# A change to a kernel

A Trainium2 kernel in Tile. Each change is traced through the code before it is run; then its result is given, and at the end why.

## The inputs

From the reference program:

~~~python
D_MODEL = 1024
BATCH = 1
SEQ = 256
DEPTH = 2
N_A_LAYERS = DEPTH // 2
N_B_LAYERS = DEPTH - N_A_LAYERS
N_DENSE_FFN = (DEPTH + 1) // 2
N_MOE_FFN = DEPTH // 2
RMS_EPS = 1e-6
ROPE_THETA = 500000.0
NEG_INF = -1e30
MLA_HEADS = 16
MLA_NOPE_DIM = 64
MLA_ROPE_DIM = 32
MLA_V_DIM = 64
MLA_Q_LORA = 384
MLA_KV_LORA = 256
MLA_QK_DIM = MLA_NOPE_DIM + MLA_ROPE_DIM
MLA_DOWN_DIM = MLA_Q_LORA + MLA_KV_LORA + MLA_ROPE_DIM
Q_BLOCK = 128
DSW_BRANCHES = ((128, 1), (512, 4), (2048, 16))
N_BR = len(DSW_BRANCHES)
DSW_HEADS = 16
DSW_HEAD_DIM = 64
DSW_ROT_DIM = DSW_HEAD_DIM // 4
DSW_WIDTH = DSW_HEADS * DSW_HEAD_DIM
DSW_BLOCK = 128
FFN_DIM = 2816
N_EXPERTS = 8
TOP_K = 2
EXPERT_DIM = 3584
kernel_name = "yoco_mla_dilated_moe_trunk"
_drawn_inputs = setup_inputs
def setup_inputs(seed: int = 0) -> dict:
    key = jax.random.key(seed)
    ks = iter(jax.random.split(key, 32))
    def w(shape, fan_in):
        return jax.random.normal(next(ks), shape, jnp.float32) * (fan_in ** -0.5)
    def gain(shape):
        return 1.0 + 0.05 * jax.random.normal(next(ks), shape, jnp.float32)
    x = jax.random.normal(next(ks), (BATCH, SEQ, D_MODEL), jnp.float32)
    offs = jax.random.randint(next(ks), (BATCH, 1), 0, 8192, dtype=jnp.int32)
    positions = offs + jnp.arange(SEQ, dtype=jnp.int32)[None, :]
    return {
        "x": x,
        "positions": positions,
        "norm_attn": gain((DEPTH, D_MODEL)),
        "norm_ffn": gain((DEPTH, D_MODEL)),
        "mla_w_down": w((N_A_LAYERS, D_MODEL, MLA_DOWN_DIM), D_MODEL),
        "mla_q_norm": gain((N_A_LAYERS, MLA_Q_LORA)),
        "mla_w_uq": w((N_A_LAYERS, MLA_Q_LORA, MLA_HEADS * MLA_QK_DIM), MLA_Q_LORA),
        "mla_kv_norm": gain((N_A_LAYERS, MLA_KV_LORA)),
        "mla_w_ukv": w((N_A_LAYERS, MLA_KV_LORA, MLA_HEADS * (MLA_NOPE_DIM + MLA_V_DIM)), MLA_KV_LORA),
        "mla_w_o": w((N_A_LAYERS, MLA_HEADS * MLA_V_DIM, D_MODEL), MLA_HEADS * MLA_V_DIM),
        "dsw_kv_norm": gain((D_MODEL,)),
        "dsw_w_kv": w((D_MODEL, 2 * N_BR * DSW_WIDTH), D_MODEL),
        "dsw_w_q": w((N_B_LAYERS, D_MODEL, N_BR * DSW_WIDTH), D_MODEL),
        "dsw_w_o": w((N_B_LAYERS, DSW_WIDTH, D_MODEL), DSW_WIDTH),
        "ffn_w_gate": w((N_DENSE_FFN, D_MODEL, FFN_DIM), D_MODEL),
        "ffn_w_up": w((N_DENSE_FFN, D_MODEL, FFN_DIM), D_MODEL),
        "ffn_w_down": w((N_DENSE_FFN, FFN_DIM, D_MODEL), FFN_DIM),
        "moe_router": w((N_MOE_FFN, D_MODEL, N_EXPERTS), D_MODEL),
        "moe_w_gate": w((N_MOE_FFN, N_EXPERTS, D_MODEL, EXPERT_DIM), D_MODEL),
        "moe_w_up": w((N_MOE_FFN, N_EXPERTS, D_MODEL, EXPERT_DIM), D_MODEL),
        "moe_w_down": w((N_MOE_FFN, N_EXPERTS, EXPERT_DIM, D_MODEL), EXPERT_DIM),
        "final_norm": gain((D_MODEL,)),
    }
def setup_inputs(seed=0):
    import zlib
    import numpy as np
    out = dict(_drawn_inputs(seed))
    spreads = {}
    factors = {}
    for name, (base, spread) in spreads.items():
        noise = np.random.default_rng([zlib.crc32(name.encode()), seed]).standard_normal(out[name].shape)
        drawn = base * np.exp(spread * noise) if base else spread * noise
        out[name] = __import__('jax').numpy.asarray(drawn.astype(out[name].dtype))
    for name, factor in factors.items():
        out[name] = (out[name] * factor).astype(out[name].dtype)
    return out
~~~

## The kernel

This version passes the check below. Parts that the changes do not touch are left out, as marked.

~~~python
import math
from collections import deque
from contextlib import ExitStack
import numpy as np
import concourse.bass as bass
import concourse.bacc as bacc
import concourse.tile as tile
from concourse import mybir
F32 = mybir.dt.float32
F32R = mybir.dt.float32r
BF16 = mybir.dt.bfloat16
I32 = mybir.dt.int32
AF = mybir.ActivationFunctionType
OP = mybir.AluOpType
AX = mybir.AxisListType
PSUM = bass.MemoryType.PSUM
P = 128
T = 256
NT = T // P
D = 1024
KD = D // P
# ... lines 22 to 32 left out
NE, ED = 8, 3584
EC = ED // 512
C_ID = 0
# ... lines 36 to 40 left out
HALVES = (slice(0, 512), slice(512, 1024))
def _constants():
# ... lines 43 to 48 left out
    for tt in range(NT):
# ... lines 50 to 59 left out
    e = np.arange(NE)
    c[:, C_TIE:C_TIE + 64] = np.where(e[None] < e[:, None], 0.0, np.finfo(np.float32).tiny).reshape(1, 64)
    for j, (half, groups) in enumerate(((ROPE // 2, (0, ROPE // 2)), (ROT // 2, (0,)))):
        f = np.power(np.float32(THETA), -np.arange(half, dtype=np.float32) * np.float32(1.0 / half))
        for s in range(0, P, 64):
            for g in groups:
# ... lines 66 to 68 left out
RS, PS = 2048, 1024
# ... lines 70 to 72 left out
class Stream:
    def __init__(self, nc):
        self.nc = nc
        self.tiles, self.pieces = [], []
# ... lines 77 to 82 left out
    def add(self, src, ks, n):
        i = len(self.tiles)
        self.tiles.append((src, sum(ks) * n))
        at = 0
        for k in ks:
            self.pieces.append((i, at, k, n))
            at += k * n
        self.left[i] = len(ks)
    def add_whole(self, src):
        self.whole.append(len(self.tiles))
        self.tiles.append((src, RS))
# ... lines 94 to 96 left out
    def give_back(self, i):
        self.free.append(self.raw.pop(i)[1])
        self.load()
    def add_raw(self, pool, n, tag="raw"):
        self.free.extend([(pool, tag)] * n)
# ... lines 102 to 110 left out
    def split(self):
        if self.n_split >= len(self.pieces):
            return False
        i, at, k, n = self.pieces[self.n_split]
# ... lines 115 to 120 left out
        self.nc.scalar.copy(wh[:, :s], t[:, at:at + s])
        self.nc.vector.tensor_sub(wl[:, :s], t[:, at:at + s], wh[:, :s].bitcast(F32))
        self.ready.append((wh, wl))
        self.n_split += 1
        self.left[i] -= 1
        if not self.left[i]:
            del self.raw[i]
            self.free.append(pool)
            self.load()
        return True
    def take(self):
        self.n_taken += 1
        while self.n_split < self.n_taken + HL - 2 and self.split():
            pass
        _, _, k, n = self.pieces[self.n_taken - 1]
        wh, wl = self.ready.popleft()
        return wh[:, :k * n].rearrange("p (k n) -> p k n", k=k), wl[:, :k * n].rearrange("p (k n) -> p k n", k=k), k
def rest_of_experts(nc, tc, a, h, parts, over, psum, sb, late, xt, ident):
    V, A, PE = nc.vector, nc.scalar, nc.tensor
    x = sb.tile([P, NT, D], F32, name="x")
    V.tensor_add(x, *parts[:2])
    V.tensor_add(x, x, parts[2])
    xT = sb.tile([P, KD, T], F32, name="xT")
    for tt in range(NT):
        for j in range(2):
            b = psum.tile([P, 512], F32, name="b4", tag="b4")
            for k in range(4):
                PE.transpose(b[:, k * P:(k + 1) * P], x[:, tt, (4 * j + k) * P:(4 * j + k + 1) * P], ident)
            V.tensor_copy(xT[:, 4 * j:4 * j + 4, tt * P:(tt + 1) * P], b.rearrange("p (k t) -> p k t", k=4))
    for e in range(NE):
        with tc.For_i(0, EC) as c:
            w = {}
            for nm in ("moe_gate", "moe_up", "moe_down"):
                src = a[nm][e, bass.ds(c, 1)].rearrange("c t p n -> p (c t) n")
                at = {"moe_gate": [(late, "raw")] * 2, "moe_up": [(xt, "xah"), (xt, "xal")]}.get(nm, [(sb, "d0"), (sb, "d1")])
                w[nm] = [pl.tile([P, RS], F32, name="raw", tag=tag) for pl, tag in at]
                for t in range(2):
                    nc.sync.dma_start(w[nm][t], src[:, t])
            for tt in range(NT):
                ps = []
                for i, nm in enumerate(("moe_gate", "moe_up")):
                    b = psum.tile([P, 512], F32, name=f"b{i}", tag=f"b{i}")
                    for k in range(KD):
                        PE.matmul(b, xT[:, k, tt * P:(tt + 1) * P], w[nm][k // 4][:, k % 4 * 512:k % 4 * 512 + 512],
                                  start=k == 0, stop=k == KD - 1)
                    ps.append(b)
                sg = sb.tile([P, 512], F32, name="sg")
                A.activation(sg, ps[0], AF.Silu)
                V.tensor_mul(sg, ps[1], sg)
                b = psum.tile([P, 512], F32, name="b2", tag="b2")
                for k in range(4):
                    PE.transpose(b[:, k * P:(k + 1) * P], sg[:, k * P:(k + 1) * P], ident)
                hT = sb.tile([P, 512], F32, name="hT")
                A.copy(hT, b)
                for n in range(2):
                    b = psum.tile([P, 512], F32, name="b3", tag="b3")
                    for k in range(4):
                        PE.matmul(b, hT[:, k * P:(k + 1) * P], w["moe_down"][n][:, k * 512:(k + 1) * 512],
                                  start=k == 0, stop=k == 3)
                    y = h[:, tt, n * 512:(n + 1) * 512]
                    V.scalar_tensor_tensor(y, b, over[:, tt, e:e + 1], y, op0=OP.mult, op1=OP.add)
def build(nc, tc, ctx, a, out):
    def pool(stack, name, bufs=1, space=None):
        kw = {} if space is None else {"space": space}
        return stack.enter_context(tc.tile_pool(name=name, bufs=bufs, reuse_waits="tile", **kw))
    const = pool(ctx, "const")
    psum = pool(ctx, "psum", 1, PSUM)
    state = pool(ctx, "state")
    gains = pool(ctx, "gains")
    tiny = pool(ctx, "tiny", 3)
    V, A, G, PE = nc.vector, nc.scalar, nc.gpsimd, nc.tensor
    S = Stream(nc)
    def add_tiles(w, n):
        per, m = w.shape[2] // n, PS // n
        for t in range(w.shape[0]):
            S.add(w[t], [min(m, per - i) for i in range(0, per, m)], n)
    w = a["w_down_q"]
    for i in range(2):
        S.add(w[0, :, i * 2 * QL:(i + 1) * 2 * QL], [2], QL)
    add_tiles(w[1:], QL)
    add_tiles(a["w_down_kv"], 288)
    for g in range(4):
        add_tiles(a["w_uq"][g:g + 1], 384)
        add_tiles(a["w_ukv"][g:g + 1], 512)
    add_tiles(a["mla_wo"], D)
    t = 0
    for n in FCH:
        for w in ("ffn_gate", "ffn_up"):
            add_tiles(a[w][t:t + KD * n // RS], n)
        t += KD * n // RS
    add_tiles(a["ffn_down"], D)
    for g in range(8):
        for w in ("dsw_k", "dsw_q", "dsw_v"):
            add_tiles(a[w][g], 384)
    add_tiles(a["dsw_wo"], D)
    order = [(e, c) for e in range(NE) for c in range(EC)]
# ... lines 217 to 225 stand in the diff
    S.halves = pool(ctx, "halves", HL)
    late = pool(ctx, "raw_late", 2)
    xt_pool = pool(ctx, "xt", 1)
    mla = ExitStack()
    mw = pool(mla, "mla_work")
    h = state.tile([P, NT, D], F32, name="h")
    xs = a["x"].rearrange("(t p) d -> p t d", p=P)
    cst = const.tile([P, C_N], F32, name="cst")
    def gain(name, pl=None, tag=None):
        src = a["gain_" + name]
        t = gains.tile([P, D], F32, name="gain") if pl is None else pl.tile([P, src.shape[0]], F32, name=tag or "gain_" + name)
        n = src.shape[0]
        nc.sync.dma_start(t[:, :n], bass.AP(tensor=src.tensor, offset=src.offset, ap=[[0, P], [1, n]]))
        return t
    nc.sync.dma_start(h[:, 0], xs[:, 0])
    nc.sync.dma_start(cst[:, :P], a["cst"][:, :P])
    gT = mw.tile([P, KD], F32, name="gT")
    nc.sync.dma_start(gT, a["gains_T"][:, :KD])
    gT2 = const.tile([P, 2, KD], F32, name="gT2")
    S.add_raw(raw, 2)
    nc.sync.dma_start(h[:, 1], xs[:, 1])
    nc.sync.dma_start(cst[:, P:], a["cst"][:, P:])
    S.add_raw(raw, 1)
    def positions(j, work):
        t = work.tile([P, T], I32, name="pos")
        src = a["positions"]
        nc.sync.dma_start(t, bass.AP(tensor=src.tensor, offset=src.offset + j * T, ap=[[0, P], [1, T]]))
        return t
    pos = positions(0, mw)
    nc.sync.dma_start(gT2.rearrange("p g k -> p (g k)"), a["gains_T"][:, KD:])
    S.add_raw(raw, RAW - 3)
    rt = const.tile([P, KD, 2 * NE], F32R, name="rt")
    ident = cst[:, C_ID:C_ID + P]
    iota = cst[:, C_IOTA:C_IOTA + P]
    half = const.tile([P, 2], F32, name="half")
    V.memset(half, -0.5)
    def bank(i, w=512):
        return psum.tile([P, 512], F32, name=f"b{i}", tag=f"b{i}")
    def mm3(o, xh, xl, wh, wl, start, stop):
        PE.matmul(o, xl, wh, start=start, stop=False)
        PE.matmul(o, xh, wh, start=False, stop=False)
        PE.matmul(o, xh, wl, start=False, stop=stop)
    def split_to(hi, lo, src):
        return A.copy(hi, src), V.tensor_sub(lo, src, hi.bitcast(F32))
    def rms(src, n, junk, eps):
        ssq = tiny.tile([P, 1], F32, name="ssq")
        A.activation(junk, src, AF.Square, accum_out=ssq)
        ms = tiny.tile([P, 1], F32, name="ms")
        V.tensor_scalar(ms, ssq, 1.0 / n, eps, op0=OP.mult, op1=OP.add)
        r = tiny.tile([P, 1], F32, name="r")
        G.tensor_tensor(r, ms, half[:, :1], op=OP.pow)
        return r
    def scaled(o, src, r, g):
        V.scalar_tensor_tensor(o, src, r, g, op0=OP.mult, op1=OP.mult)
    def to_halves(x, hi, lo, tt, classes=1):
# ... lines 281 to 286 left out
        return split_to(hi, lo, x)
    def to_T(src, xh, xl, tt, banks):
        for j, b in enumerate(banks):
            for k in range(4):
                PE.transpose(b[:, k * P:(k + 1) * P], src[:, (4 * j + k) * P:(4 * j + k + 1) * P], ident)
            ks = slice(4 * j, 4 * j + 4)
            to_halves(b.rearrange("p (k t) -> p k t", k=4), xh[:, ks], xl[:, ks], tt)
    def mean(ssq):
        ms = tiny.tile([P, 1], F32, name="ms")
        V.scalar_tensor_tensor(ms, ssq[:, :1], EPS, ssq[:, 1:], op0=OP.add, op1=OP.add)
        return ms
    def root(ms):
        r = tiny.tile([P, 1], F32, name="r")
        G.tensor_tensor(r, ms, half[:, :1], op=OP.pow)
        return r
    def square_of_h(tt, n, junk, ssq):
        A.activation(junk, h[:, tt, HALVES[n]], AF.Square, scale=1.0 / 32, accum_out=ssq[:, n:n + 1])
    def mean_of_h(tt, junks):
        ssq = tiny.tile([P, 2], F32, name="ssq2")
        for n, junk in enumerate(junks):
            square_of_h(tt, n, junk, ssq)
        return mean(ssq)
    def rms_of_h(tt, junk):
        return root(mean_of_h(tt, [junk[:, cols] for cols in HALVES]))
    def norm_T(g, dst, banks):
        with tc.high_priority():
            xn = xt_pool.tile([P, NT, D], F32, name="xn", tag="o")
            for tt in range(NT):
                r = rms_of_h(tt, xn[:, tt])
                for cols in HALVES:
                    scaled(xn[:, tt, cols], h[:, tt, cols], r, g[:, cols])
                to_T(xn[:, tt], *dst, tt, [bank(b) for b in banks[tt]])
    def gained_T(gains, banks, classes=1):
        x = xt_pool.tile([P, NT, KD, P], F32, name="xn", tag="o")
        parts = []
        with tc.high_priority():
            for tt in range(NT):
                for j, b in enumerate(banks[tt]):
                    b = bank(b)
                    for k in range(4):
                        PE.transpose(b[:, k * P:(k + 1) * P], h[:, tt, (4 * j + k) * P:(4 * j + k + 1) * P], ident)
                    parts.append((tt, slice(4 * j, 4 * j + 4), b.rearrange("p (k t) -> p k t", k=4)))
        after = ()
        for g, dst in gains:
            with ExitStack() as order:
                if after:
                    for i in after:
                        order.enter_context(tc.issue_after(i.ins))
                else:
                    order.enter_context(tc.high_priority())
                for tt, ks, b in parts:
                    V.tensor_mul(x[:, tt, ks], b, g[:, ks, None].to_broadcast([P, 4, P]))
                    after = to_halves(x[:, tt, ks], *(d[:, ks] for d in dst), tt, classes)
    def xt(name):
        return tuple(xt_pool.tile([P, KD, T], F32R, name=f"{name}{s}", tag=f"xa{s}") for s in "hl")
# ... lines 342 to 345 left out
    def proj(outs, xh, xl, kk, n, step=None, of=natural):
        c = 0
        while c < kk:
            wh, wl, k = S.take()
            for tt in range(NT):
                for i in range(k):
                    mm3(outs[tt][:, :n], of(xh, c + i, tt), of(xl, c + i, tt), wh[:, i], wl[:, i], c + i == 0, c + i == kk - 1)
# ... lines 353 to 355 left out
    def proj_T(banks, xh, xl, kk, n, step=None, taken=()):
        c, m = 0, n // P
        taken = deque(taken)
        while c < kk:
            wh, wl, k = taken.popleft() if taken else S.take()
            for j in range(m):
                o = banks[j // 2][:, j % 2 * T:j % 2 * T + T]
                cols = slice(j * P, (j + 1) * P)
                for i in range(k):
                    first = c + i == 0 and j % 2 == 0
                    last = c + i == kk - 1 and j in (m - 1, j | 1)
                    PE.matmul(o, wh[:, i, cols], xl[:, c + i], start=first, stop=False)
                    PE.matmul(o, wh[:, i, cols], xh[:, c + i], start=False, stop=False)
                    PE.matmul(o, wl[:, i, cols], xh[:, c + i], start=False, stop=last)
# ... lines 370 to 372 left out
    def out_proj(oh, ol, kk, banks, tail, step):
        ws = []
        for c in range(kk):
            step(c)
            wh, wl, _ = S.take()
            ws.append((c, wh, wl))
            if c < kk - tail:
                out_mm(oh, ol, kk, banks, ws, range(NT))
                ws = []
        for tt in range(NT):
            for n in range(2):
                out_mm(oh, ol, kk, banks, ws, [tt], [n])
                with tc.high_priority():
                    V.tensor_add(h[:, tt, n * 512:(n + 1) * 512], banks[tt][n], h[:, tt, n * 512:(n + 1) * 512])
    def out_mm(oh, ol, kk, banks, ws, tts, ns=range(2)):
        for c, wh, wl in ws:
            for tt in tts:
                for n in ns:
                    mm3(banks[tt][n], oh[:, c, tt * P:(tt + 1) * P], ol[:, c, tt * P:(tt + 1) * P],
                        wh[:, 0, n * 512:(n + 1) * 512], wl[:, 0, n * 512:(n + 1) * 512], c == 0, c == kk - 1)
    bg = deque()
    def run(n=1):
        while bg and n > 0:
            bg.popleft()()
            n -= 1
    def swapped(o, src):
        for r in range(0, P, 32):
            A.copy(o[r:r + 32], src[r ^ 32:(r ^ 32) + 32])
    zero = mw.tile([P, 512], BF16, name="zero")
    V.memset(zero, 0.0)
    b = bank(7)
    for _ in range(WARM):
# ... lines 405 to 408 left out
    for tt in range(NT):
        ms = mean_of_h(tt, [bank(2), bank(3)])
        eps0.append(mw.tile([P, 1], F32, name=f"eps{tt}"))
        V.tensor_scalar(eps0[tt], ms, EPS, None, op0=OP.mult)
        r0.append(root(ms))
    g_lora = gain("lora", mw)
    causal = mw.tile([P, T], F32, name="causal")
    nc.sync.dma_start(causal, a["masks"][:, :T])
    def angles(j, pos, co, si, work):
# ... lines 418 to 421 left out
        V.tensor_scalar(ang, ang, cst[:, C_FREQ + j:C_FREQ + j + 1], None, op0=OP.mult)
        V.tensor_scalar(ki, ang, 1.0 / (2 * math.pi), None, op0=OP.mult)
        V.tensor_copy(kf, ki)
        for part in (6.28125, 1.93500518798828125e-3, 3.01991598195675e-07):
            V.scalar_tensor_tensor(ang, kf, -part, ang, op0=OP.mult, op1=OP.add)
        V.tensor_scalar(ang, ang, 3.1415925, -3.1415925, op0=OP.min, op1=OP.max)
        V.tensor_scalar(co, ang, -1.0, None, op0=OP.mult)
        V.tensor_max(co, co, ang)
        V.tensor_scalar(co, co, -1.0, math.pi / 2, op0=OP.mult, op1=OP.add)
        A.activation(si, ang, AF.Sin)
        A.activation(co, co, AF.Sin)
# ... lines 433 to 463 left out
    for tt in range(NT):
        later.append(lora(bkv[tt][:, :KVL], KVL, g_lora[:, QL:QL + KVL], ckvT, bank(4 + tt), tt))
        src = bkv[tt][:, KVL:KVL + ROPE].rearrange("p (s d) -> p s d", s=2)
        for at in (0, 64 + ROPE // 2):
# ... lines 468 to 476 left out
        for rows, dst in zip((slice(0, 64), slice(64, P)), dsts):
# ... lines 478 to 480 left out
        for tt in range(NT):
# ... lines 482 to 489 left out
    oTh, oTl = (mw.tile([P, KD, T], F32R, name=f"oT{s}") for s in "hl")
# ... lines 491 to 493 left out
        V.tensor_tensor_reduce(pt, src, mask, scale=-scale, scalar=1e30, op0=OP.add, op1=OP.min, accum_out=neg)
        A.activation(pt, pt, AF.Exp, bias=neg, scale=-1.0, accum_out=sm)
# ... lines 496 to 565 left out
        for tt in range(NT):
# ... lines 567 to 586 left out
    fT = tuple(fw.tile([P, FK, T], F32R, name=f"fT{s}") for s in "hl")
    turns = gains.tile([P, D], F32, name="gain")
# ... lines 589 to 591 left out
    for n in FCH:
        for i in range(2):
# ... lines 594 to 598 left out
            if not i:
                sg = []
                for j, t in enumerate(b):
                    sg.append(fw.tile([P, 512], F32, name=f"sg{j}"))
                    A.activation(sg[j], t, AF.Silu)
        hb = []
        for j, t in enumerate(b):
            hb.append(fw.tile([P, 512], F32, name=f"hb{j}", bufs=2))
# ... lines 607 to 619 left out
    xq = tuple(late.tile([P, RS], F32R, name="raw").rearrange("p (k t) -> p k t", k=KD) for _ in "hl")
    masks = dx.tile([P, NT * DK], F32, name="masks")
    nc.sync.dma_start(masks, a["masks"][:, T:])
    router = dx.tile([P, KD, NE], F32, name="router")
# ... lines 624 to 628 left out
    for tt in range(NT):
        rs.append(dx.tile([P, P], F32, name=f"rs{tt}"))
        r = root(mean_of_h(tt, [bank(6), bank(7)]))
        V.tensor_copy(rs[tt], r.to_broadcast([P, P]))
    def factors():
        b = bank(3)
        for tt in range(NT):
            PE.matmul(b[:, :T].rearrange("p (c i) -> p c i", c=4)[..., tt * 32:tt * 32 + 32], rs[tt],
                      ident.rearrange("p (i c) -> p c i", c=4), start=True, stop=True)
        row = dx.tile([P, T], F32, name="row")
# ... lines 639 to 641 left out
        for tt in range(NT):
            PE.transpose(b[:, T + tt * P:T + (tt + 1) * P], row[:, tt * P:(tt + 1) * P], ident)
        V.tensor_copy(rcol, b[:, T:].rearrange("p (t n) -> p t n", t=NT)[:, :, 0])
    bg.append(factors)
    bg.append(lambda: split_to(rt[:, :, :NE], rt[:, :, NE:], router))
    dw = pool(dsw, "dsw_attn")
    oT = xt_pool.tile([P, KD, T], F32, name="oT1", tag="o")
    dsw_scale = 1.0 / math.sqrt(HD)
    rot = [0, 3]
    def rb():
        rot[0] ^= 1
        return bank(3 + rot[0])
    def next4():
        rot[1] = (rot[1] + 1) % 4
        return bank((0, 1, 2, 5)[rot[1]])
    def turned(nm, b0, b1):
        t = dw.tile([P, NBR, T], F32, name=f"d{nm}T", bufs=2)
        u = dw.tile([P, NBR, T], F32, name="dsw", bufs=2)
        parts = ((slice(0, 2), b0.rearrange("p (j t) -> p j t", j=2)), (slice(2, 3), b1[:, None, :T]))
        for js, b in parts:
# ... lines 662 to 665 left out
        hi, lo = (dw.tile([P, T], F32R, name=f"d{nm}T{x}", bufs=2) for x in "hl")
        split_to(hi, lo, t[:, 0])
        return t, hi, lo
    def dsw_pair(g):
        c = {"pt": {}, "pT": {}}
        qT, kT, v = qTs[g], kTs[g], vs[g]
        def scores(qt):
            def go():
                b = [bank(3), bank(4)] if g == 7 and qt else [bank(6), bank(7)]
                q = slice(qt * P, (qt + 1) * P)
                for n, (i, j) in enumerate(((2, 1), (1, 1), (1, 2))):
                    for s in range(2):
                        rows = slice(64 * s, 64 * s + 64)
                        PE.matmul(b[s][:, :T], qT[i][rows, q], kT[j][rows], start=n == 0, stop=n == 2)
                for j in range(2):
                    cls = slice(qt * P + 64 * j, qt * P + 64 * j + 64)
                    for br, at in ((1, T + 64 * j), (2, T + 64 - 64 * j)):
                        for s in range(2):
                            rows = slice(64 * s, 64 * s + 64)
                            PE.matmul(b[s][64 * j:64 * j + 64, at:at + 64], qT[0][rows, br, cls], kT[0][rows, br, cls],
                                      start=True, stop=True)
                neg = dw.tile([P, 2], F32, name="neg", bufs=4)
                sm = dw.tile([P, 2], F32, name="sm", bufs=4)
                for s in range(2):
                    pt = dw.tile([P, DK], F32, name="dpt", bufs=6)
                    softmax(pt, b[s][:, :DK], masks[:, qt * DK:(qt + 1) * DK], dsw_scale, neg[:, s:s + 1], sm[:, s:s + 1])
                    c["pt"][qt, s] = pt
                rc = dw.tile([P, 2], F32, name="rc", bufs=4)
                V.reciprocal(rc, sm)
                for s in range(2):
                    pt = c["pt"][qt, s]
                    V.tensor_scalar(pt, pt, rc[:, s:s + 1], None, op0=OP.mult)
            return go
        def trans(qt, s):
            def go():
                if s not in c["pT"]:
                    c["pT"][s] = dw.tile([P, 3, NT, P], F32, name="dpT", bufs=3)
                b = rb()
                for i in range(3):
                    PE.transpose(b[:, i * P:(i + 1) * P], c["pt"][qt, s][:, i * P:(i + 1) * P], ident)
                (A.copy if s else V.tensor_copy)(c["pT"][s][:, :, qt], b[:, :DK].rearrange("p (k q) -> p k q", k=3))
            return go
        def av():
            b = rb()
            rows = [slice(64 * s, 64 * s + 64) for s in range(2)]
            pT = c["pT"]
            for kt in range(NT):
                for s in range(2):
                    PE.matmul(b[rows[s], :T], v[:, kt, 0, s], pT[s][:, kt].rearrange("p a q -> p (a q)"), start=kt == 0, stop=False)
            for k in range(4):
                for s in range(2):
                    PE.matmul(b[rows[s], 64 * k:64 * k + 64], v[:, k // 2, 1 + k % 2, s], pT[s][:, 2, k // 2, rows[k % 2]],
                              start=False, stop=k == 3)
            A.copy(oT[:, g].rearrange("p (i c) -> p c i", c=4), b[:, :T].rearrange("p (c i) -> p c i", c=4))
        return [scores(0), scores(1), trans(0, 0), trans(0, 1), trans(1, 0), trans(1, 1), av]
    qTs, kTs, vs = {}, {}, {}
    for g in range(8):
        for nm, x, dsts in (("k", xkv, kTs), ("q", xq, qTs)):
            b = [next4(), next4()]
            proj_T(b, *x, KD, 384, run)
            dsts[g] = turned(nm, *b)
        b = [next4(), next4()]
        proj(b, *xkv, KD, 384, run)
        vs[g] = dw.tile([P, NT, 3, 2, HD], F32, name="dv", bufs=2)
        for tt in range(NT):
            t, f = vs[g][:, tt], b[tt][:, :384].rearrange("p (b s d) -> p b s d", b=NBR, s=2)
            r = rcol[:, tt:tt + 1]
            V.tensor_scalar(t[:64, :2], f[:64, :2], r[:64], None, op0=OP.mult)
            V.tensor_scalar(t[64:, ::2], f[64:, :2], r[64:], None, op0=OP.mult)
            A.activation(t[64:, 1], f[:64, 2], AF.Copy, scale=r[:64])
            A.activation(t[:64, 2], f[64:, 2], AF.Copy, scale=r[64:])
        bg.extend(dsw_pair(g))
    S.add_raw(late, 2)
    oTh, oTl = xt("oT")
    def step(c):
        if c >= last:
            run(99)
        split_to(oTh[:, c], oTl[:, c], oT[:, c])
        run(2)
    out_proj(oTh, oTl, KD, [[bank(0), bank(1)], [bank(2), bank(5)]], KD - last, step)
    dsw.close()
    moe = ExitStack()
    g_ffn1 = gain("ffn1")
    ms = pool(moe, "moe_state")
    work = ExitStack()
    S.add_raw(pool(work, "raw_more", RAW_MORE[1]), RAW_MORE[1])
    mo = pool(work, "moe_work")
    for x in "hl":
        S.add_raw(xt_pool, 1, f"xa{x}")
    comb = ms.tile([P, NT, NE], F32, name="comb")
    over = ms.tile([P, NT, NE], F32, name="over")
    posx = ms.tile([P, NT, NE], F32, name="posx")
    most = ms.tile([P, 1], I32, name="most")
    early = mo.tile([P, 2 * P], F32, name="early", tag="msg")
    trib, oneb = (early[:, i * 64:(i + 1) * 64].bitcast(BF16) for i in range(2))
    V.tensor_scalar(trib, iota, cst[:, C_ROW:C_ROW + 1], None, op0=OP.is_gt)
    V.memset(oneb, 1.0)
    identb = ms.tile([P, P], BF16, name="identb")
    V.tensor_copy(identb, ident)
    rw = pool(work, "route")
    tie = cst[:, C_TIE:C_TIE + 64].rearrange("p (e j) -> p e j", e=NE)
    xnT = tuple([pl.tile([P, 4, T], F32R, name=f"x{t}{s}") for pl, t in ((mo, "g"), (ms, "p"))] for s in "hl")
    xr = xt_pool.tile([P, NT, D], F32, name="xr", tag="o")
    lg = rw.tile([P, NT, NE], F32, name="lg")
    sel = rw.tile([P, NT, NE], F32, name="sel")
    selb = rw.tile([P, NT, NE], BF16, name="selb")
    urgent = tc.high_priority()
    urgent.__enter__()
    for tt in range(NT):
        r = rms_of_h(tt, xr[:, tt])
        for cols in HALVES:
            scaled(xr[:, tt, cols], h[:, tt, cols], r, g_ffn1[:, cols])
    for tt in range(NT):
        for j in range(2):
            to_T(xr[:, tt, j * 512:(j + 1) * 512], xnT[0][j], xnT[1][j], tt, [bank(((3, 4), (6, 7))[tt][j])])
        b = bank((5, 3)[tt])
        for k in range(KD):
            for i in range(2):
                PE.matmul(b[:, :2 * NE], of_halves(xnT[1 - i], k, tt), rt[:, k], start=k + i == 0, stop=k + i == KD)
        V.tensor_reduce(lg[:, tt], b[:, :2 * NE].rearrange("p (s e) -> p e s", s=2), axis=AX.X, op=OP.add)
        gt = early[:, P + tt * 64:P + tt * 64 + 64].rearrange("p (e j) -> p e j", e=NE)
        rank = rw.tile([P, NE], F32, name="rank")
        lj = lg[:, tt][:, None, :].to_broadcast([P, NE, NE])
        le = lg[:, tt][:, :, None].to_broadcast([P, NE, NE])
        V.tensor_sub(gt, lj, le)
        V.tensor_tensor(gt, gt, tie, op=OP.is_ge)
        V.tensor_reduce(rank, gt, axis=AX.X, op=OP.add)
        V.tensor_scalar(selb[:, tt], rank, 1.5, None, op0=OP.is_lt)
        V.tensor_scalar(sel[:, tt], rank, 1.5, None, op0=OP.is_lt)
    b = bank(4)
    PE.matmul(b[:, 0:NE], trib, selb[:, 0], start=True, stop=True)
    PE.matmul(b[:, NE:2 * NE], trib, selb[:, 1], start=True, stop=False)
    PE.matmul(b[:, NE:2 * NE], oneb, selb[:, 0], start=False, stop=True)
    PE.matmul(b[:, 2 * NE:3 * NE], oneb, selb[:, 0], start=True, stop=False)
    PE.matmul(b[:, 2 * NE:3 * NE], oneb, selb[:, 1], start=False, stop=True)
    V.scalar_tensor_tensor(posx, b[:, :2 * NE].rearrange("p (t e) -> p t e", t=NT), 1.0, sel, op0=OP.add, op1=OP.mult)
    V.tensor_scalar(posx, posx, -1.0, None, op0=OP.add)
    more = ms.tile([P, NE], I32, name="more")
    mf = rw.tile([P, NE], F32, name="mf")
    V.tensor_scalar(mf, b[:, 2 * NE:3 * NE], 64.5, None, op0=OP.is_gt)
    V.scalar_tensor_tensor(more, b[:, 2 * NE:3 * NE], 96.5, mf, op0=OP.is_gt, op1=OP.add)
    mf = rw.tile([P, 1], F32, name="mf1")
    V.tensor_reduce(mf, b[:, 2 * NE:3 * NE], axis=AX.X, op=OP.max)
    V.tensor_copy(most, mf)
    urgent.__exit__(None, None, None)
    def weights_of_experts():
        m1 = rw.tile([P, NT], F32, name="m1")
        V.tensor_reduce(m1, lg, axis=AX.X, op=OP.max)
        ex = rw.tile([P, NT, NE], F32, name="ex")
        V.tensor_sub(ex, lg, m1[:, :, None].to_broadcast([P, NT, NE]))
        A.activation(ex, ex, AF.Exp)
        V.tensor_mul(ex, ex, sel)
        den = rw.tile([P, NT], F32, name="den")
        V.tensor_reduce(den, ex, axis=AX.X, op=OP.add)
        V.reciprocal(den, den)
        V.tensor_mul(comb, ex, den[:, :, None].to_broadcast([P, NT, NE]))
        V.tensor_scalar(over, posx, P - 0.5, None, op0=OP.is_gt)
        V.tensor_mul(over, over, comb)
    xg, ohT = {}, {}
    def slots(e, dt=BF16, tag="oh"):
        oh = mo.tile([P, NT * P], dt, name="oh", tag=tag).rearrange("p (t s) -> p t s", t=NT)
        for tt in range(NT):
# ... lines 828 to 848 stand in the diff
            parts.extend(ms.tile([P, NT, D], BF16, name=f"xp{s}") for s in "hl")
            parts.append(xr.rearrange("p t d -> p (t d)").bitcast(BF16).rearrange("p (t d s) -> p t d s", t=NT, s=2)[..., 1])
        x = xr[:, tt, HALVES[n]]
        for t in parts[:2]:
            A.copy(t[:, tt, HALVES[n]], x)
            V.tensor_sub(x, x, t[:, tt, HALVES[n]])
    def free_raw(pools, dt=F32R):
        i = next(i for i, x in enumerate(S.free) if x[0] in pools)
        pl, tag = S.free[i]
        del S.free[i]
        return pl.tile([P, RS], dt, name="raw", tag=tag)
    fin = {}
    def final_half(n):
        if not fin:
            for nm in ("gain", "o", "junk"):
                fin[nm] = free_raw((raw,), F32).rearrange("p (t d) -> p t d", t=NT)
            src = a["gain_final"]
            nc.sync.dma_start(fin["gain"][:, 0], bass.AP(tensor=src.tensor, offset=src.offset, ap=[[0, P], [1, D]]))
            fin["ssq"] = ms.tile([P, NT, 2], F32, name="fin_ssq")
        for tt in range(NT):
# ... lines 869 to 952 stand in the diff
    gh = ms.tile([P, NT, 512], F32, name="xph")
# ... lines 954 to 983 stand in the diff
        return tc.issue_after(last.ins) if last else ExitStack()
    for i in range(n + 2):
        e, c = order[i] if i < n else (None, None)
        todo = {}
        if i >= 2:
            e2, c2 = order[i - 2]
            todo.setdefault(e2, []).append(lambda g, i=i, c2=c2: down_b(c2, g, hT_b[i - 2], w[i - 2, "down"]))
# ... lines 991 to 1018 stand in the diff
        if i < n:
            give_back(i, "gu")
# ... lines 1021 to 1031 stand in the diff
                last = down(c1, hT_a.pop(i - 1), ya, w[i - 1, "down"])
            if c1 == EC - 1:
                y[e1] = returned(ya)
        if i < n:
            with behind():
                hT_a[i], last = turned_a(sg_a.pop(i))
            sg_b[i] = hidden_b()
            run(1)
    work.close()
    many = nc.values_load(most[0:1, 0:1], min_val=0, max_val=T)
    with tc.If(many > P):
        rest = ExitStack()
        rest_of_experts(nc, tc, a, h, [*parts[:2], xr], over, psum, pool(rest, "rest"), late, xt_pool, ident)
        rest.close()
        final_half(0)
    final_half(1)
    moe.close()
    od = out.rearrange("(t p) d -> p t d", p=P)
    rs = [root(mean(fin["ssq"][:, tt])) for tt in range(NT)]
    for tt, r in enumerate(rs):
        x, y = (fin["o"][:, tt, cols] for cols in HALVES)
        A.activation(x, x, AF.Copy, scale=r)
        A.dma_start(od[:, tt, HALVES[0]], x)
        scaled(y, h[:, tt, HALVES[1]], r, fin["gain"][:, 0, HALVES[1]])
        nc.sync.dma_start(od[:, tt, HALVES[1]], y)
def _rows(w, n, per):
    kk, nn = w.shape
    return w.reshape(kk // P // per, per, P, nn // n, n).transpose(3, 0, 2, 1, 4).reshape(nn // n, kk // P // per, P, per * n)
def _inputs(x, positions, norm_attn, norm_ffn, mla_w_down, mla_q_norm, mla_w_uq, mla_kv_norm, mla_w_ukv, mla_w_o,
            dsw_kv_norm, dsw_w_kv, dsw_w_q, dsw_w_o, ffn_w_gate, ffn_w_up, ffn_w_down, moe_router, moe_w_gate,
            moe_w_up, moe_w_down, final_norm):
    n = {}
    n["x"] = x[0]
    n["positions"] = np.stack([positions.reshape(T), positions.reshape(64, 4).T.reshape(T)])
    n["cst"], n["masks"] = _constants()
    n["gains_T"] = np.concatenate([g.reshape(KD, P).T for g in (norm_attn[0], dsw_kv_norm, norm_attn[1])], 1)
    n["gain_ffn0"], n["gain_ffn1"] = norm_ffn[0], norm_ffn[1]
    n["gain_lora"] = np.concatenate([mla_q_norm[0], mla_kv_norm[0]])
    n["gain_final"] = final_norm
    n["router"] = _rows(moe_router[0], NE, KD)[0, 0]
# ... lines 1072 to 1080 left out
    n["mla_wo"] = _rows(mla_w_o[0], D, 2)[0]
    n["dsw_wo"] = _rows(dsw_w_o[0], D, 2)[0]
    for nm, w in (("ffn_gate", ffn_w_gate[0]), ("ffn_up", ffn_w_up[0])):
        cuts = np.cumsum([0] + FCH)
        n[nm] = np.concatenate([_rows(w[:, lo:hi], hi - lo, RS // (hi - lo))[0] for lo, hi in zip(cuts, cuts[1:])])
    n["ffn_down"] = _rows(ffn_w_down[0], D, 2)[0]
    turned = np.concatenate([np.arange(ROT // 2), np.arange(ROT, 40), np.arange(ROT // 2, ROT), np.arange(40, HD)])
    def heads(w, cols=slice(None)):
        w = w.reshape(D, NBR, 8, 2, HD)[..., cols].transpose(0, 2, 1, 3, 4).reshape(D, NBR * DH * HD)
        return _rows(w, 384, 4)
    kv = dsw_w_kv.reshape(D, 2, NBR * DH * HD)
    n["dsw_k"], n["dsw_v"], n["dsw_q"] = heads(kv[:, 0], turned), heads(kv[:, 1]), heads(dsw_w_q[0], turned)
    for nm, w in (("moe_gate", moe_w_gate), ("moe_up", moe_w_up)):
        n[nm] = np.stack([_rows(w[0, e], 512, 4) for e in range(NE)])
    n["moe_down"] = moe_w_down[0].reshape(NE, EC, 4, P, 2, 512).transpose(0, 1, 4, 3, 2, 5).reshape(NE, EC, 2, P, RS)
    return n
def kernel(**inputs):
# ... lines 1098 to 1101 left out
    out = nc.dram_tensor("out", (T, D), F32, kind="ExternalOutput").ap()
# ... lines 1103 to 1105 left out
    return r.results[0]["out"].reshape(1, T, D)
~~~

## The check

Each version is built for the chip and then run in the instruction-level simulator with its race detector on. The run must end, and the outputs must be finite and agree with the reference within bounds. A version can fail by a data race, a semaphore race, a deadlock, NaN or inf, wrong values, a read of memory that it has not written, or a refusal by the build. The simulator fills memory that was never written with NaN and refuses most reads of bytes that still belong to an earlier tile. Tile gives a tile its slot at its first write; tiles of one tag take their slots in the order in which the code first writes them, while other ready work may be reordered; a deadlock over slots is found when the kernel is built. The race detector takes semaphore waits and drains, with what follows from them, as order. Queue order serves between TensorE's matmuls and transposes, except in the row-tile case below; on another engine it does not order a compute instruction's write after an earlier compute instruction's read, whatever the distance. It also counts as data races, when nothing orders them, two engines on one PSUM bank and 32-partition quadrant, reads included; two matmuls from different row tiles of one tiling mode into one bank and quadrant; and two Pool instructions in which different Q7 cores both read or both write the same 16 partitions, the cores being counted from each operand's start partition. A wait on an engine's compute instruction covers its earlier compute instructions. Most reads of SBUF or PSUM bytes last written under another tensor's name are refused, padding included.

## Change 1, to the kernel above

~~~diff
--- before.py
+++ after.py
@@ -217,9 +217,11 @@
     for i, (e, c) in enumerate(order):
         if not i:
             add_tiles(a["moe_gate"][e, c], 512)
-        for nm, at in (("moe_gate", i), ("moe_up", i + 1), ("moe_down", i)):
-            for t in range(2 if at else 0):
-                S.add_whole(a[nm][order[i - 1] if nm == "moe_down" else (e, c)][t])
+        for t in range(2):
+            for nm in ("moe_gate", "moe_up")[not i:]:
+                S.add_whole(a[nm][e, c][t])
+        for t in range(2 if i else 0):
+            S.add_whole(a["moe_down"][order[i - 1]][t])
     for t in range(2):
         S.add_whole(a["moe_down"][order[-1]][t])
     raw = pool(ctx, "raw", RAW)
@@ -828,21 +830,20 @@
             V.tensor_scalar(oh[:, tt], iota, posx[:, tt, e:e + 1], None, op0=OP.is_equal)
         return oh
     def slots_T(e, oh):
-        b = bank(5)
+        b = bank(1)
         for tt in range(NT):
             PE.matmul(b[:, tt * P:(tt + 1) * P], oh[:, tt], identb, start=True, stop=True)
         ohT[e] = mo.tile([P, T], F32R, name="ohT", bufs=2)
         A.copy(ohT[e], b[:, :T])
-    def gather(e, xs, oh):
-        xg[e] = mo.tile([P, KD, P], F32, name="xg" + "hl"[e % 2])
+    def gather(e, xs, oh, j, b):
+        if not j:
+            xg[e] = mo.tile([P, KD, P], F32, name="xg" + "hl"[e % 2])
         of = [(x, tt) for x in xs for tt in range(NT)]
-        for j in range(2):
-            b = bank((5, 3)[j])
-            for i in range(4):
-                for n, (x, tt) in enumerate(of):
-                    PE.matmul(b[:, i * P:(i + 1) * P], x[:, tt, (4 * j + i) * P:(4 * j + i + 1) * P], oh[:, tt],
-                              start=n == 0, stop=n == len(of) - 1)
-            A.copy(xg[e][:, 4 * j:4 * j + 4], b.rearrange("p (k s) -> p k s", k=4))
+        for i in range(4):
+            for n, (x, tt) in enumerate(of):
+                PE.matmul(b[:, i * P:(i + 1) * P], x[:, tt, (4 * j + i) * P:(4 * j + i + 1) * P], oh[:, tt],
+                          start=n == 0, stop=n == len(of) - 1)
+        A.copy(xg[e][:, 4 * j:4 * j + 4], b.rearrange("p (k s) -> p k s", k=4))
     parts = []
     def part(tt, n):
         if not parts:
@@ -869,84 +870,6 @@
             square_of_h(tt, n, fin["junk"][:, tt, HALVES[n]], fin["ssq"][:, tt])
             if not n:
                 G.tensor_mul(fin["o"][:, tt, HALVES[n]], h[:, tt, HALVES[n]], fin["gain"][:, 0, HALVES[n]])
-    guB, tB, yB = bank(2), bank(4), bank(7)
-    for b in (guB, tB, yB):
-        V.memset(b, 0.0)
-    def group(g):
-        return slice(64 + 32 * g, 96 + 32 * g)
-    def columns(w, k, q):
-        return w[k // 4][:, k % 4 * 512 + q * 256:k % 4 * 512 + q * 256 + 256]
-    def gate_up(e, gu, ws):
-        for i, w in ws:
-            for k in range(KD):
-                for q in range(2):
-                    x = PE.matmul(gu[64 * q:64 * q + 64, i * 256:(i + 1) * 256], xg[e][:, k, :64], columns(w, k, q),
-                              start=i + k == 0, stop=i == 1 and k == KD - 1, skip_group_check=True)
-        return x
-    def gate_up_b(e, g, ws):
-        for k in range(KD):
-            for i, w in ws:
-                for q in range(2):
-                    at = 64 * i + 32 * q
-                    PE.matmul(guB[at:at + 32, g * 256:(g + 1) * 256], xg[e][:, k, group(g)], columns(w, k, q),
-                              start=g + k == 0, stop=k == KD - 1, skip_group_check=True)
-    def hidden(gu):
-        sg = mo.tile([P, 256], F32, name="sg", bufs=2)
-        A.activation(sg, gu[:, :256], AF.Silu)
-        V.tensor_mul(sg, gu[:, 256:], sg)
-        return sg
-    def hidden_b():
-        sg = mo.tile([P, 512], F32, name="msg")
-        A.activation(sg[64:], guB[:64], AF.Silu)
-        V.tensor_mul(sg[64:], guB[64:], sg[64:])
-        return sg
-    def turned_a(sg):
-        b = bank(3)
-        for j in range(2):
-            x = PE.transpose(b[:, j * P:(j + 1) * P], sg[:, j * P:(j + 1) * P], ident)
-        t = mo.tile([P, 256], F32, name="hTa", bufs=2)
-        V.tensor_copy(t, b[:, :256])
-        return t.rearrange("p (j q s) -> p q j s", j=2, q=2), x
-    def turn_b(g, sg):
-        for j in range(2):
-            at = g * P + j * 64
-            PE.transpose(tB[:, at:at + 64], sg[64:, g * 256 + j * P:g * 256 + (j + 1) * P], ident[64:, 64:])
-    def turned_b():
-        t = mo.tile([P, 256], F32, name="hTb")
-        A.copy(t, tB[:, :256])
-        return t.rearrange("p (g j q s) -> p g q j s", g=2, j=2, q=2)
-    def down(c, hT, y, w):
-        for kt in range(4):
-            for n in range(2):
-                x = PE.matmul(y[64 * n:64 * n + 64], hT[:, kt // 2, kt % 2], w[n][:, kt * 512:(kt + 1) * 512],
-                          start=c + kt == 0, stop=c == EC - 1 and kt == 3, skip_group_check=True)
-        return x
-    def down_b(c, g, hT, w):
-        for kt in range(4):
-            for q in range(4):
-                at = kt * 512 + q % 2 * 256
-                PE.matmul(yB[32 * q:32 * q + 32, g * 256:(g + 1) * 256], hT[:, g, kt // 2, kt % 2], w[q // 2][:, at:at + 256],
-                          start=g + c + kt == 0, stop=c == EC - 1 and kt == 3, skip_group_check=True)
-    def returned(y):
-        f = gains.tile([P, D], F32, name="gain")
-        for n, cols in enumerate(HALVES):
-            (V.tensor_copy if n else A.copy)(f[:64, cols], y[64 * n:64 * n + 64])
-        return f
-    def scatter(e, f):
-        for q in range(4):
-            for g in range(2):
-                (V.tensor_copy if g else A.copy)(f[group(g), q * 256:(q + 1) * 256], yB[32 * q:32 * q + 32, g * 256:(g + 1) * 256])
-        for n, cols in enumerate(HALVES):
-            ye = mo.tile([P, 2, 512], F32R, name="ye")
-            split_to(ye[:, 0], ye[:, 1], f[:, cols])
-            for tt in range(NT):
-                b = bank((5, 3)[tt])
-                for i in range(2):
-                    PE.matmul(b, ohT[e][:, tt * P:(tt + 1) * P], ye[:, i], start=i == 0, stop=i == 1)
-                x = h[:, tt, cols]
-                V.scalar_tensor_tensor(x, b, comb[:, tt, e:e + 1], x, op0=OP.mult, op1=OP.add)
-            if e == NE - 1 and not n:
-                final_half(0)
     gb = [bank(0), bank(1)]
     proj(gb, *xnT, KD, 512, of=of_halves)
     S.add_raw(S.halves, HL, "w")
@@ -954,30 +877,114 @@
     for tt in range(NT):
         A.copy(gh[:, tt], gb[tt])
     oh = slots(0, F32, "msg")
-    gather(0, [xr], oh)
-    def gate_of_all(o, slots, q, first):
-        for tt in range(NT):
-            PE.matmul(o, oh[:, tt, slots], gh[:, tt, q * 256:(q + 1) * 256], start=first and tt == 0, stop=False, skip_group_check=True)
+    for j in range(2):
+        gather(0, [xr], oh, j, bank((5, 3)[j]))
+    guB, yB, turns = [bank(2), bank(4)], [bank(7), bank(5)], bank(3)
+    for b in (*guB, *yB, turns):
+        V.memset(b, 0.0)
+    def group(g):
+        return slice(64 + 32 * g, 96 + 32 * g)
+    def rows(w, k):
+        return w[k // 4][:, k % 4 * 512:k % 4 * 512 + 512]
+    def quadrant(g, i, part):
+        at = 64 * (g ^ part) + 32 * i
+        return slice(at, at + 32)
+    def gate_up(e, gu, ws):
+        for k in range(KD):
+            for i, w in ws:
+                x = PE.matmul(gu[64 * i:64 * i + 64], xg[e][:, k, :64], rows(w, k), start=k == 0, stop=k == KD - 1)
+        return x
+    def gate_up_b(e, g, ws):
+        for k in range(KD):
+            for i, w in ws:
+                PE.matmul(guB[g][quadrant(g, i, k % 2)], xg[e][:, k, group(g)], rows(w, k), start=k < 2, stop=k >= KD - 2)
+    def hidden(gu):
+        sg = mo.tile([P, 512], F32, name="sg")
+        A.activation(sg[64:], gu[:64], AF.Silu)
+        V.tensor_mul(sg[64:], gu[64:], sg[64:])
+        return sg
+    def added(o, other, b, g):
+        own, of = (slice(64 * x, 64 * x + 64) for x in (g, 1 - g))
+        A.copy(other[own], b[of])
+        V.tensor_add(o[own], b[own], other[own])
+    def hidden_b():
+        t = mo.tile([P, 512], F32, name="msg")
+        u = mo.tile([P, 512], F32, name="ub")
+        for g in range(2):
+            added(t, u, guB[g], g)
+            gate, up = (quadrant(g, i, 0) for i in range(2))
+            A.activation(u[up], t[gate], AF.Silu)
+            V.tensor_mul((t, u)[g][:32], t[up], u[up])
+        return t, u
+    def turned_a(sg):
+        for j in range(4):
+            x = PE.transpose(turns[:, j * 64:j * 64 + 64], sg[64:, j * P:(j + 1) * P], ident[64:, 64:])
+        t = mo.tile([P, 256], F32, name="hTa", bufs=2)
+        V.tensor_copy(t, turns[:, :256])
+        return t.rearrange("p (j s) -> p j s", j=4), x
+    def turn_b(g, sg):
+        for j in range(4):
+            at = 256 + g * P + j * 32
+            PE.transpose(turns[:, at:at + 32], sg[g][:32, j * P:(j + 1) * P], ident[:32, :32])
+    def turned_b():
+        t = mo.tile([P, 256], F32, name="hTb")
+        A.copy(t, turns[:, 256:])
+        return t.rearrange("p (g j s) -> p g j s", g=2, j=4)
+    def down(c, hT, y, w):
+        for kt in range(4):
+            for n in range(2):
+                x = PE.matmul(y[64 * n:64 * n + 64], hT[:, kt], w[n][:, kt * 512:(kt + 1) * 512],
+                              start=c + kt == 0, stop=c == EC - 1 and kt == 3)
+        return x
+    def down_b(c, g, hT, w):
+        for kt in range(4):
+            for n in range(2):
+                PE.matmul(yB[g][quadrant(g, n, kt % 2)], hT[:, g, kt], w[n][:, kt * 512:(kt + 1) * 512],
+                          start=c == 0 and kt < 2, stop=c == EC - 1 and kt >= 2)
+    def returned(y):
+        f = gains.tile([P, D], F32, name="gain")
+        for n, cols in enumerate(HALVES):
+            (V.tensor_copy if n else A.copy)(f[:64, cols], y[64 * n:64 * n + 64])
+        return f
+    def returned_b(f):
+        u = mo.tile([P, 512], F32, name="ub")
+        for g in range(2):
+            own = slice(64 * g, 64 * g + 64)
+            A.copy(u[own], yB[g][64 - 64 * g:128 - 64 * g])
+            for n, cols in enumerate(HALVES):
+                q = quadrant(g, n, 0)
+                V.tensor_add(f[group(g), cols], yB[g][q], u[q])
+    def scatter(e, f, n, tt, ye={}):
+        cols = HALVES[n]
+        if not tt:
+            ye[0] = mo.tile([P, 2, 512], F32R, name="ye")
+            split_to(ye[0][:, 0], ye[0][:, 1], f[:, cols])
+        b = bank(1)
+        for i in range(2):
+            PE.matmul(b, ohT[e][:, tt * P:(tt + 1) * P], ye[0][:, i], start=i == 0, stop=i == 1)
+        x = h[:, tt, cols]
+        V.scalar_tensor_tensor(x, b, comb[:, tt, e:e + 1], x, op0=OP.mult, op1=OP.add)
+        if e == NE - 1 and tt and not n:
+            final_half(0)
     slots_T(0, slots(0))
     bg.extend(lambda tt=tt, n=n: part(tt, n) for tt in range(NT) for n in range(2))
     groups, w, held, sg_a, sg_b, hT_a, hT_b, y = {}, {}, {}, {}, {}, {}, {}, {}
-    def take(i, what, n=2):
+    def take(i, what, n):
         got = [S.take_whole() for _ in range(n)]
-        held.setdefault((i, what), []).extend(j for j, _ in got)
+        held[i, what] = [j for j, _ in got]
         return [t for _, t in got]
     def give_back(i, what):
         for j in held.pop((i, what)):
             S.give_back(j)
-    def count(e):
-        groups[e] = nc.tensor.value_load(more[0:1, e:e + 1], min_val=0, max_val=2)
     def where_more(e, todo):
         with tc.If(groups[e] > 0):
             for f in todo:
                 f(0)
-        with tc.If(groups[e] > 1):
-            for f in todo:
-                f(1)
-    count(0)
+            with tc.If(groups[e] > 1):
+                for f in todo:
+                    f(1)
+    for e in range(NE):
+        groups[e] = nc.tensor.value_load(more[0:1, e:e + 1], min_val=0, max_val=2)
     n = len(order)
     last = None
     def behind():
@@ -991,28 +998,32 @@
         if 1 <= i <= n:
             todo.setdefault(order[i - 1][0], []).append(lambda g, i=i: turn_b(g, sg_b[i - 1]))
         if i < n:
-            ws = [(0, take(i, "gu"))] if i else []
-            ws.append((1, take(i, "gu")))
-            gu = bank(i % 2)
-            if not i:
-                for q in range(2):
-                    gate_of_all(gu[64 * q:64 * q + 64, :256], slice(64), q, True)
+            gu = bank(0)
+            if i:
+                got = take(i, "gu", 4)
+                ws = [(0, got[::2]), (1, got[1::2])]
+            else:
+                ws = [(1, take(i, "gu", 2))]
+                for tt in range(NT):
+                    PE.matmul(gu[:64], oh[:, tt, :64], gh[:, tt], start=tt == 0, stop=tt == NT - 1)
                 def first_b(g):
-                    for q in range(2):
-                        gate_of_all(guB[32 * q:32 * q + 32, g * 256:(g + 1) * 256], group(g), q, g == 0)
+                    for tt in range(NT):
+                        PE.matmul(guB[g][quadrant(g, 0, tt)], oh[:, tt, group(g)], gh[:, tt], start=True, stop=True)
                 todo[0] = [first_b]
             with behind():
                 last = gate_up(e, gu, ws)
             sg_a[i] = hidden(gu)
             todo.setdefault(e, []).append(lambda g, e=e, ws=ws: gate_up_b(e, g, ws))
-            if c == EC - 1 and e + 1 < NE:
-                oh = slots(e + 1)
-                gather(e + 1, parts, oh)
-                count(e + 1)
-            if not c and e:
-                slots_T(e, oh)
             if i == 2:
                 weights_of_experts()
+            if e + 1 < NE and c >= EC - 2:
+                if c == EC - 2:
+                    oh = slots(e + 1)
+                gather(e + 1, parts, oh, c - (EC - 2), bank(1))
+            else:
+                if not c and e:
+                    slots_T(e, oh)
+                run(1)
         for e1, fs in todo.items():
             with behind():
                 where_more(e1, fs)
@@ -1021,11 +1032,15 @@
         if i >= 2:
             give_back(i - 2, "down")
             if c2 == EC - 1:
-                scatter(e2, y.pop(e2))
+                f = y.pop(e2)
+                returned_b(f)
+                bg.extend(lambda e2=e2, f=f, n=n, tt=tt: scatter(e2, f, n, tt) for n in range(2) for tt in range(NT))
+                if e2 == NE - 1:
+                    run(99)
         if 1 <= i <= n:
             hT_b[i - 1] = turned_b()
             e1, c1 = order[i - 1]
-            w[i - 1, "down"] = take(i - 1, "down")
+            w[i - 1, "down"] = take(i - 1, "down", 2)
             if c1 == 0:
                 ya = bank(6)
             with behind():
~~~

### Trace

1. Hunks in order.
   - Stream order: gate and up pieces interleave by `t`, then the down pieces of `order[i - 1]`.
   - `slots_T` moves to bank 1. `gather` takes `j` and a bank.
   - The old MoE helpers go, among them `tB` and the 256-column layouts.
   - New helpers: `guB` in banks 2 and 4, `yB` in 7 and 5, `turns` in 3. `sg` is 512 wide with one buffer, `ub` is a new tag, `returned_b` is new, and a split `scatter` uses bank 1.
   - `take` needs `n`. The Ifs nest, and all eight `value_load` calls come first.
   - The loop uses `gu = bank(0)`, gathers at c=5 and 6, and puts scatters in `bg`.

2. Do stream and takes agree? `("moe_gate", "moe_up")[not i:]` gives only up at i=0, where `take(i, "gu", 2)` takes up t0, t1. At i=1 the stream holds gate0, up0, gate1, up1, down(0)0, down(0)1. `got[::2]` is gate0, gate1 and `got[1::2]` is up0, up1, then `take(i - 1, "down", 2)` follows. At i=56 (n=56) the trailing loop supplies down(55). Four plus two tiles are held, returned at the same points as before. Agreement holds on every trip.

3. Do the interleaved accumulation groups clear each other? `gate_up` writes `gu[0:64]` and `gu[64:128]`, each starting at k=0. The Trainium skill's PSUM page bounds the clear by bank × quadrants written, so the two are independent. `gate_up_b`, g=0: even k goes to partitions 0 and 32, odd k to 64 and 96. For g=1 the parts swap. `start=k < 2` starts each quadrant once and `stop=k >= 6` ends it once. `down_b` does the same with kt parity, starting at c=0, kt 0 and 1, and stopping at c=6, kt 2 and 3. Every group now has its own start and stop over its own region, so removing `skip_group_check` leaves no startless group. `av` already interleaves two partition regions of a bank without that flag.

4. Trip i=0. `gu[:64]` gets both tt of `oh`×`gh`, start at tt=0 and stop at tt=1. `first_b` puts tt=0 in part 0 and tt=1 in part 1, each with start and stop. `todo[0] = [first_b]` precedes the append of `gate_up_b`, which writes only i=1 quadrants. The two parts sum later. The F32 `oh` in tag `msg` is last read here, before `hidden_b` writes the next `msg`.

5. `hidden_b`, g=0: `u[0:64]` receives `b[64:128]`, and `t[0:64] = b[0:64] + u[0:64]`. Gate is at 0:32 and up at 32:64. Silu goes to `u[32:64]` and the product to `t[:32]`. For g=1: `u[64:128]` from `b[0:64]`, gate 64:96, up 96:128, product to `u[:32]`, which g=0 no longer needs. `turn_b` reads `sg[g][:32]`, which are exactly t and u. The two SBUF inputs of `tensor_mul` share a start quadrant, and the additions have one PSUM input each. With no group taken, the banks hold the memset zeros or finite older values.

6. `turns` receives 64-row transposes from partition 64 (columns 0–255) and 32-row transposes from partition 0 (columns 256–511), in the same bank and quadrants. Are two row tiles in flight there together? Their tiling modes differ. Moreover `V.tensor_copy(t, turns[:, :256])` waits for the first kind, and the next `turn_b` has to wait for that bank reader. `A.copy(t, turns[:, 256:])` stands likewise before the next `turned_a`. The two kinds are therefore separated by semaphore waits. The transposes accumulate nothing, so cleared bits do no harm.

7. Indices of the turned tiles. `turned_a` gives four [128,64] blocks, indexed `hT[:, kt]`. `turn_b` writes 256+128g+32j, read as (g j s) = 2×4×32. Down weights are laid out as n, P, kt, 512, so `w[n][:, kt * 512:...]` meets hidden chunk kt. The single `hTb` is read by `down_b` in trip i+1 before that trip's `turned_b`.

8. `returned_b`: g=0 copies `yB[0][64:128]` into `u[0:64]`, g=1 copies `yB[1][0:64]` into `u[64:128]`. `f[64:96]` and `f[96:128]` then take both column halves from quadrants 64g+32n. With `returned` filling `f[:64]`, all 128 rows are written before `split_to`. Tag `ub` is free: `turn_b` of the same trip has already read the old u. Unused slots multiply zero rows of `ohT` with finite numbers.

9. Lifetimes with deferred scatters. Expert 0: `returned` at i=7, `returned_b` at i=8, which queues four closures. The end of i=8 runs one, i=9 two, i=10 the last. The next `gain` tile is written at i=14. `ohT[0]` has two buffers, and `slots_T` for expert 2 comes at i=14. `ye={}` keeps the tile from tt=0 to tt=1, and the queue order is n outer, tt inner. The lambda defaults bind the generator's own n, not `len(order)`. The last expert reaches i=57, where `run(99)` empties the queue, with `final_half(0)` after both tt of half 0.

10. Gathers. The four `part` closures run at i=0 and 1 (two runs per trip), before the first use of `parts` at i=5. Trip 5 makes `oh` and j=0, trip 6 j=1, trip 7 `slots_T`. `xg[e + 1]` uses the other h/l tag, whose last reader was in expert e-1. Bank 1 serves gather, `slots_T` and scatter in turn, each evacuated by A or V. Its earlier holder `gb[1]` is copied to `gh` first.

11. Other banks: gathers of expert 0 use 5 and 3 before `yB[1]` and `turns` take them by memset. Bank 6 stays `ya`. `gu` is read by `hidden` before the next trip, and the one `sg` is read by `turned_a` in the same trip. Only `sg[64:]` is written and only that is read.

12. Control and space. The condition `> 1` nested in `> 0` gives the same cases, because `more` is 0, 1 or 2. An expert keeps its value for all seven chunks, so no later matmul lacks its starting one. Eight live PE registers are modest. `sg` is 2×1 KiB before and 1×2 KiB after, so growth is `ub`, 2 KiB. The total cannot be formed from the printed lines. Rebinding `turns` comes after all the `turned` calls.

13. No fault was found. The riskiest new access is the shared `turns` bank with two row-tile shapes, closed by the copies `V.tensor_copy(t, turns[:, :256])` and `A.copy(t, turns[:, 256:])` between them. What remains is the 2 KiB of space and the builder's view of nested Ifs. The forecast is a pass.

Verdict before the run: it passes the check (chance of passing: 77 in 100).

### Result

The version passed the check. It also gave the right result on a Trainium2 chip.

## Why change 1 passed

A near version failed with a data race:

~~~text
PsumBankConflict: PSUM bank conflict (core 0): PE WRITE(b3_6490) and the earlier PE WRITE(b3_6490) both use PSUM bank 5, partitions 0-31, and nothing orders them: the earlier instruction is PE instruction #5176 and engine PE is only synchronized with PE instructions through #5172. PSUM collision: two Tensor Engine matmuls from different row tiles (stationary operands at SBUF partitions 0 and 64, tiling mode 32x128) write the same PSUM bank quadrant (partitions 0-127 and 0-127) without ordering. The PE array runs different row tiles of one tiling mode concurrently; on trn2 this is NRT error 1004 (PSUM_COLLISION) at 4 or more fp32 columns per matmul and silently wrong sums at 1-2 columns.
[cut]
~~~

From that version to this one:

~~~diff
--- before.py
+++ after.py
@@ -915,6 +915,6 @@
             gate, up = (quadrant(g, i, 0) for i in range(2))
             A.activation(u[up], t[gate], AF.Silu)
-            V.tensor_mul(t[gate], t[up], u[up])
-        return t
+            V.tensor_mul((t, u)[g][:32], t[up], u[up])
+        return t, u
     def turned_a(sg):
         for j in range(4):
@@ -924,8 +924,7 @@
         return t.rearrange("p (j s) -> p j s", j=4), x
     def turn_b(g, sg):
-        at = 64 * g
         for j in range(4):
-            PE.transpose(turns[:, 256 + g * P + j * 32:256 + g * P + j * 32 + 32], sg[at:at + 32, j * P:(j + 1) * P],
-                         ident[at:at + 32, at:at + 32])
+            at = 256 + g * P + j * 32
+            PE.transpose(turns[:, at:at + 32], sg[g][:32, j * P:(j + 1) * P], ident[:32, :32])
     def turned_b():
         t = mo.tile([P, 256], F32, name="hTb")
~~~

The place that could most easily break is `turn_b`. Inside `where_more`, `f(0)` and then `f(1)` transpose into the one bank `turns`, with no reader between them. The near version took its data from `sg[at:at + 32]` with `at = 64 * g`, so the stationary operands started at partitions 0 and 64. The message names exactly those row tiles, tiling mode 32x128, and bank 5; the earlier write is PE instruction #5176, and at the later write PE is ordered only through #5172. Disjoint columns do not help, since both write the same bank and quadrant.

Here `V.tensor_mul((t, u)[g][:32], t[up], u[up])` puts group 1's product at the first 32 partitions of `u`. `PE.transpose(turns[:, at:at + 32], sg[g][:32, ...], ident[:32, :32])` then reads both groups from partition 0: one row tile, where queue order serves. The overwrite of `u[:32]` is safe because g=0 has already used it.

The 64-row transposes of `turned_a`, from partition 64, meet the 32-row ones only across `V.tensor_copy(t, turns[:, :256])` or `A.copy(t, turns[:, 256:])`. The deciding rule, that TensorE writes from different row tiles of one tiling mode may not share a bank and quadrant unordered, is in the message and in the Trainium skill's PSUM page.

The trace in hindsight. The forecast was right. Step 6 came nearest: it saw the shared bank `turns`, recorded "32-row transposes from partition 0", and closed `turned_a` against `turn_b` by the copies between them. It did not ask about `turn_b(0)` against `turn_b(1)`, the pair with no copy between, which is safe only because both start at partition 0. Step 5 recorded the product going to `u[:32]` without saying what that placement prevents. The result settles the doubts of steps 12 and 13: the added 2 KiB of `ub` fits and the nested Ifs build. Step 12's space total rests on left-out lines.

To carry over. When a change packs several small transposes or matmuls with fewer than 128 contraction rows into one PSUM bank, list the start partition and row count of each stationary operand; any two of one tiling mode with different starts that write the same quadrant need a wait or an explicit drain between them, separate banks, or, as here, one common start partition.
